# A change to a kernel

A Trainium2 kernel in raw Bass. Each change is traced through the code before it is run; then its result is given, and at the end why.

## The inputs

From the reference program:

~~~python
D_MODEL = 1024
BATCH = 1
SEQ = 1024
DEPTH = 1
DEC_BATCH = 8
DEC_SEQ = 1
PAST_LEN = 1024
PAGE_SIZE = 128
ATTN_HEADS = 16
ATTN_KV_HEADS = 4
HEAD_DIM = 64
ATTN_GROUP = ATTN_HEADS // ATTN_KV_HEADS
WINDOW = 128
ATTN_BLOCK = WINDOW
REL_BUCKETS = 32
REL_MAX_DIST = 128
RWKV_HEAD = 64
RWKV_HEADS = D_MODEL // RWKV_HEAD
RWKV_DIM = RWKV_HEADS * RWKV_HEAD
LORA_W = 64
LORA_A = 64
LORA_G = 128
RWKV_IN = 3 * RWKV_DIM + LORA_W + LORA_A + LORA_G
Q_DIM = ATTN_HEADS * HEAD_DIM
KV_DIM = ATTN_KV_HEADS * HEAD_DIM
IN_TOTAL = Q_DIM + 2 * KV_DIM + RWKV_IN + 2 * D_MODEL
PEER_HEADS = 8
N_KEYS = 128
N_EXPERTS = N_KEYS * N_KEYS
PEER_TOPK = 16
PEER_KEY_DIM = 128
PEER_HALF = PEER_KEY_DIM // 2
PEER_BLOCK = 128
LN_EPS = 1e-5
GN_EPS = 64e-5
DEEPNORM_ALPHA = (2.0 * DEPTH) ** 0.25
DEEPNORM_BETA = (8.0 * DEPTH) ** -0.25
kernel_name = "hybrid_swa_rwkv7_peer_step"
~~~

The reference program's inputs, by name, type and shape:

~~~text
x_prompt: float32 [1, 1024, 1024]
x_sample: float32 [8, 1, 1024]
cache_win_k: float32 [1, 8, 128, 4, 64]
cache_win_v: float32 [1, 8, 128, 4, 64]
state_wkv: float32 [1, 8, 16, 64, 64]
state_shift: float32 [1, 8, 3328]
rel_bias: float32 [32, 16]
w_in: float32 [1, 1024, 6912]
attn_sinks: float32 [1, 16]
w_branch_attn: float32 [1, 1024, 1024]
w_branch_rwkv: float32 [1, 1024, 1024]
w_out: float32 [1, 1024, 1024]
rwkv_mu: float32 [1, 3328]
rwkv_w0: float32 [1, 1024]
rwkv_w_up: float32 [1, 64, 1024]
rwkv_a0: float32 [1, 1024]
rwkv_a_up: float32 [1, 64, 1024]
rwkv_g_up: float32 [1, 128, 1024]
rwkv_k_k: float32 [1, 1024]
rwkv_k_a: float32 [1, 1024]
rwkv_r_k: float32 [1, 1024]
rwkv_lnx_g: float32 [1, 1024]
rwkv_lnx_b: float32 [1, 1024]
ln1_g: float32 [1, 1024]
ln1_b: float32 [1, 1024]
peer_q: float32 [1, 1024, 1024]
peer_keys: float32 [1, 8, 2, 128, 64]
peer_u: float32 [1, 16384, 1024]
peer_v: float32 [1, 16384, 1024]
ln2_g: float32 [1, 1024]
ln2_b: float32 [1, 1024]
~~~

## The kernel

This version passes the check below. Parts that the changes do not touch are left out, as marked.

~~~python
import math
from contextlib import ExitStack, contextmanager
import numpy as np
import concourse.bass as bass
from concourse import mybir
F32 = mybir.dt.float32
U32 = mybir.dt.uint32
ALU = mybir.AluOpType
ACT = mybir.ActivationFunctionType
AX_X = mybir.AxisListType.X
P = 128
DM = 1024
KT = DM // P
NP = 1024
# ... lines 15 to 20 left out
WIN = 128
NB = NP // WIN
NPAIR = NH // 2
# ... lines 24 to 30 left out
T_Q, T_K, T_V, T_XWA, T_XG, T_GA, T_GB, T_PAIR = 0, 8, 10, 12, 13, 14, 22, 30
N_PLAIN = T_PAIR
# ... lines 33 to 38 left out
PH, NKEY, TOPK = 8, 128, 16
SLOTS = PH * TOPK
CAND = [(i, TOPK // (i + 1)) for i in range(TOPK)]
NCAND = sum(n for _, n in CAND)
# ... lines 43 to 46 left out
NFIRST = sum((a1 - a0) * (b1 - b0) for a0, a1, b0, b1 in RUNS_FIRST)
PLACE = [sum(n for _, n in CAND[:a]) + b for a, b in BY_RANK]
assert sorted(PLACE) == list(range(NCAND)) and all((a + 1) * (b + 1) > FIRST8 for a, b in BY_RANK[NFIRST:])
LOW = -3.0e38
EARLY = [0, 1]
FETCHED_1 = [0, 1]
# ... lines 53 to 59 stand in the diff
TGW = 32
NTG = P // TGW
# ... lines 62 to 66 left out
assert NCH * PER_CHUNK < 1 << 24 and STREWN == DENSE[:1]
class Steps:
    def __init__(self, *names):
        self.at = {n: i + 1 for i, n in enumerate(names)}
        self.n = len(names)
        assert len(self.at) == self.n
    def after(self, name, turn=0):
        return turn * self.n + self.at[name]
class Part:
    def __init__(self, tag, t0, n, dec):
        self.tag, self.t0, self.n, self.dec = tag, t0, n, dec
        self.N = n + (NS if dec else 0)
        self.NB, self.NC, self.b0 = n // WIN, n // CL, t0 // WIN
        self.first, self.last = t0 == 0, t0 + n == NP
        self.spans = [(slice(0, n), slice(t0, t0 + n))] + ([(slice(n, self.N), slice(NP, NT))] if dec else [])
        self.ng = 1 if self.N <= 512 else 2
        self.gn = self.N // self.ng
        self.gz = self.gn if self.first else self.gn + 1
        self.z0 = 1 if self.first else 0
        self.x0 = 0 if self.first else t0 - 1
        self.xw = self.ng * self.gz
        self.zw = self.z0 + self.xw
        assert self.gn * self.ng == self.N and self.zw >= 1 + self.N
    def grouped(self, ap):
        return ap.rearrange("p (a b) -> p a b", a=self.ng)
PARTS = [Part("e_", 0, WIN * len(EARLY), True), Part("l_", WIN * len(EARLY), NP - WIN * len(EARLY), False)]
@contextmanager
def signals(nc, tag=""):
    made = []
    def sem(name):
        made.append(nc.alloc_semaphore(tag + name))
        return made[-1]
    yield sem
    nc.clear_and_free_semaphores(made)
# ... lines 101 to 103 left out
class Chooser:
    def __init__(self, nc, T, link, rows=P, heads=PH):
        self.V, self.dve, self.T, self.link, self.n = nc.vector, None, T, link, 0
        self.rows, self.heads, self.at_once = rows, heads, min(2, heads)
# ... lines 108 to 118 left out
    def row(self, n):
        c, x = n // self.heads, n % self.heads
        T = self.T
# ... lines 122 to 141 left out
    def best(self, x):
        T = self.T
        self.best16(T["cand"][:, x, :], T["c2"][:, :], T["fv"][:, x, :], T["fi"][:, x, :])
    def expert_of(self, x):
        V, T, H = self.V, self.T, self.at_once
# ... lines 147 to 191 left out
    def act(self, act, n):
        pass
# ... lines 194 to 199 left out
class Rows:
    def __init__(self, nc, A, sb, sem, blocks, later, h_also, RING, HB, LAG_W, LAG_V, first=None, begun=0):
        self.nc, self.A = nc, A
        self.blocks, self.later, self.hs = blocks, later, blocks + h_also
        self.RING, self.HB, self.LAG_W, self.LAG_V = RING, HB, LAG_W, LAG_V
        self.first, self.c0 = first, 0 if first is None else 1
        self.begun, self.b0 = begun, 1 if begun else 0
        self.NG = SLOTS // 4
        self.NGT = len(blocks) * self.NG
        self.TOTAL = self.NGT + LAG_V + 2
        self.T = A["tiles"]
        self.ring = sb("w_ring", [P, RING, DM])
        self.ln = sb("w_ln", [P, 2, DM])
        self.h = [sb(f"w_h{j}", [P, DM]) for j in range(HB)]
        self.yacc = [sb(f"w_yacc{j}", [P, DM]) for j in range(2)]
        self.dots, self.wts = sb("w_dots", [P, SLOTS]), sb("w_wts", [P, SLOTS])
        self.st, self.ag, self.rs = sb("w_st", [P, 2, 6]), sb("w_ag", [P, 2]), sb("w_rs", [P, 1])
        names = "ln_in used gelu_done var std y_done h_free sc_in scs_read fv_done fe_done idx_done link".split()
        self.S = {n: sem("w_" + n) for n in names}
        self.h_in, self.y_out = ([sem(f"w_{n}{j}") for j in range(2)] for n in ("h_in", "y_out"))
        self.got = [sem(f"w_got{r}") for r in range(RING)]
        self.ch = Chooser(nc, self.T, self.S["link"])
        self.sp_at = self.pool_at = self.act_at = self.dve_at = 0
# ... lines 223 to 227 left out
    def landed(self, q):
        return 16 * (q // self.RING + 1)
# ... lines 230 to 243 left out
    def begin(self, sp, done=0):
# ... lines 245 to 252 left out
    def sp(self, sp, n):
        for g in range(self.sp_at, min(self.sp_at + n, self.TOTAL + 3)):
            b, x = g // self.NG, g % self.NG
# ... lines 256 to 258 left out
                self.store_y(sp, b - 1)
            if g == 0 and self.c0 and self.later[0] is not None:
# ... lines 261 to 267 stand in the diff
    def pool(self, pool, n):
        for g in range(self.pool_at, min(self.pool_at + n, self.NGT + self.LAG_V)):
            if g % self.NG == 0 and g < self.NGT and g // self.NG + self.c0:
                pool.wait_ge(self.S["idx_done"], g // self.NG + self.c0)
# ... lines 272 to 286 left out
    def act(self, act, n):
        S, dots = self.S, self.dots
        for g in range(self.act_at, min(self.act_at + n, self.TOTAL)):
            x = g - 1
            if 0 <= x < self.NGT:
                o = slice(4 * (x % self.NG), 4 * (x % self.NG) + 4)
                act.wait_ge(S["used"], self.u_at(4 * x + 3) + 1)
                act.activation(dots[:, o], dots[:, o], ACT.Gelu).then_inc(S["gelu_done"], 1)
            b, x = g // self.NG, g % self.NG
            if x == self.LAG_V and b:
                act.wait_ge(S["var"], b)
                act.activation(self.rs[:, :], self.rs[:, :], ACT.Sqrt).then_inc(S["std"], 1)
            if x == 28 and b < len(self.blocks) and self.later[b] is not None:
                self.soften(act, b + self.c0, self.later[b])
        self.act_at += n
# ... lines 302 to 311 left out
    def dve(self, dve, n):
        self.ch.dve = dve
        for s in range(self.dve_at, min(self.dve_at + n, 8 * self.TOTAL)):
# ... lines 315 to 318 left out
                self.weights(dve, g - self.LAG_W)
            if x >= 4 and 0 <= g - self.LAG_V < self.NGT:
# ... lines 321 to 327 stand in the diff
    def dot(self, dve, n):
        b, q, s, V, ring = n // SLOTS, self.u_at(n), n % SLOTS, self.nc.vector, self.ring
        if s == 0:
            dve.wait_ge(self.h_in[b % self.HB], 16 * (b // self.HB + 1))
        dve.wait_ge(self.got[q % self.RING], self.landed(q))
        V.tensor_tensor_reduce(ring[:, q % self.RING, :], ring[:, q % self.RING, :], self.h[b % self.HB][:, :], 1.0, 0.0, ALU.mult, ALU.add,
                               self.dots[:, s:s + 1]).then_inc(self.S["used"], 1)
    def weights(self, dve, y):
        o = slice(4 * (y % self.NG), 4 * (y % self.NG) + 4)
# ... lines 337 to 339 left out
    def add(self, dve, n):
# ... lines 341 to 346 left out
        dve.wait_ge(self.got[q % self.RING], self.landed(q))
# ... lines 348 to 364 left out
        S, V = self.S, self.nc.vector
# ... lines 366 to 375 left out
        S, V = self.S, self.nc.vector
# ... lines 377 to 390 left out
def load_keys(sp, A, pt, held, kv_in):
    lo, at = (0, WIN) if pt.first else (pt.t0 - WIN, 0)
    for name, t in (("kT", T_K), ("vT", T_V)):
        sp.dma_start(held[name][:, :, at:], A["zT"][t:t + 2, :, lo:pt.t0 + pt.n].rearrange("t p c -> p t c")).then_inc(kv_in, 16)
# ... lines 395 to 400 stand in the diff
    NBUF = 2
    STEPS_ = pt.NB * UNITS
    SLOTS_ = STEPS_ + 2
    NBL, final, n = pt.NB, pt.last, pt.n
# ... lines 405 to 410 stand in the diff
    assert 0 <= more <= SLOTS_
# ... lines 412 to 417 left out
    assert o == len(left)
# ... lines 419 to 436 left out
    with ExitStack() as ctx:
        xT, ident = A["sb_xT"], A["sb_ident"]
        sb = lambda x, s: ctx.enter_context(nc.sbuf_tensor(pt.tag + x, s, F32))
        psum = lambda x, s: ctx.enter_context(nc.psum_tensor(pt.tag + x, s, F32))
        x0 = pt.t0 - pt.x0
# ... lines 442 to 451 left out
        on = [sb(f"a_on{j}", [P, UN * HD]) for j in range(2)]
# ... lines 453 to 458 left out
        sem = ctx.enter_context(signals(nc, pt.tag))
        tab_in, ones_done, tab_psum, tab_done, tab_out = (sem("p_" + x) for x in ("tab_in", "ones_done", "tab_psum", "tab_done", "tab_out"))
        const_in, x_in, z_psum, z_sbuf = sem("p_const_in"), sem("p_x_in"), sem("p_z_psum"), sem("p_z_sbuf")
        two = lambda x: [sem(f"{x}{j}") for j in range(2)]
        w_in, z_out, q_in, at_out = [sem(f"p_w_in{j}") for j in range(3)], two("p_z_out"), two("a_q_in"), two("a_at_out")
# ... lines 464 to 466 left out
        PER_Z = 16 * len(pt.spans)
        zdec, znat = (sb("p_zdec", [P, NS, N_PLAIN]), sb("p_znat", [P, 2, P])) if pt.dec else (None, None)
        HALF = NS // 2
        assert HALF * N_PLAIN <= P
        zn_out, turned_pe, turned_act = sem("p_zn_out"), sem("p_turned_pe"), sem("p_turned_act")
        N_PRE = (2 if pt.first else 0) + 1
        V0 = 1 if pt.first else 0
        N_V = NBL + 1 - V0
        turned = [(vT, (b + V0) * WIN, t) for b in range(N_V) for t in range(2)] + [(kT, n, t) for t in range(2 if final else 0)]
        WPS = UN * 2 * WIN
# ... lines 477 to 483 stand in the diff
        block = ctx.enter_context(nc.Block())
# ... lines 485 to 502 stand in the diff
                for d, s in ((relb[0:REL_ROWS - 1, :], A["rel_bias"]), (oneh[:, :], A["onehot"])):
# ... lines 504 to 506 left out
                load_bias(sp, A, held, att_in)
# ... lines 508 to 518 stand in the diff
                    sp.wait_ge(tab_out, 16)
# ... lines 520 to 526 stand in the diff
                elif u < N_PLAIN:
                    share = slot_groups * (u + 1 - U0) // (N_PLAIN - U0)
                    bg.sp(sp, share - rows_of)
                    rows_of = share
                    while blocks < NBL and (u - U0 - 1) * NG >= (blocks - 1) * UNITS * len(left) // SLOTS_:
# ... lines 532 to 534 left out
            assert blocks == NBL
            if pt.first:
                sp.wait_ge(const_in, 48)
            if final:
                sp.wait_ge(pre_act, N_PRE_ACT)
                sp.dma_start(A["win_k_p"], knat[:, :]).then_inc(win_out, 16)
# ... lines 541 to 553 stand in the diff
                    mm = pe.matmul(zp[v % 2][:, 0:GN], w[u % 3][:, k, :], xT[:, k, x0 + g * GN:x0 + (g + 1) * GN],
                                   start=(k == 0), stop=(k == KT - 1))
# ... lines 556 to 562 stand in the diff
                    pe.wait_ge(tab_in, 32)
                    pe.wait_ge(ones_done, 1)
                    pe.matmul(tabp, relb[:, :], oneh[:, :], start=True, stop=True).then_inc(tab_psum, 1)
            if pt.first:
# ... lines 567 to 572 left out
            for s in range(SLOTS_):
# ... lines 574 to 598 left out
                if 0 <= m < STEPS_:
                    j, u = m // UNITS, m % UNITS
                    pe.wait_ge(act_done, AC.after(f"cp{m}"))
                    if m >= 1:
                        pe.wait_ge(dve_done, DV.after(f"on{m - 1}"))
# ... lines 604 to 611 left out
                if m >= 0:
                    pe.wait_ge(dve_done, DV.after(f"on{m}"))
                    if m >= 1:
                        pe.wait_ge(act_done, AC.after(f"ac{m - 1}"))
                    for x in range(2):
                        mm = pe.transpose(atp[:, 0, x, :], on[m % 2][:, x * P:(x + 1) * P], ident[:, :])
                    mm.then_inc(pe_done, 1)
# ... lines 619 to 625 stand in the diff
                mm.then_inc(turned_pe, 1)
# ... lines 627 to 636 stand in the diff
                if g < NG - 1:
                    return
# ... lines 639 to 648 stand in the diff
                    act.wait_ge(tab_psum, 1)
                    act.activation(tab[:, :], tabp, ACT.Copy).then_inc(tab_done, 1)
            act.wait_ge(pre_pe, 1)
            for j in range(2):
                w_ = min(WPS, len(turned) * P - j * WPS)
                wv = min(w_, 2 * N_V * P - j * WPS)
                if wv > 0:
                    a = V0 * NKV * HD + j * WPS
                    act.activation(vnat[:, :, :].rearrange("p a b -> p (a b)")[:, a:a + wv], flat[j][:, 0:wv], ACT.Copy).then_inc(pre_act, 1)
                if final and w_ > wv:
                    act.activation(knat[:, :], flat[j][:, wv:w_], ACT.Copy).then_inc(pre_act, 1)
            for s in range(SLOTS_):
                m = s - 1
                if 0 <= m < STEPS_:
# ... lines 663 to 665 left out
                    act.activation(PTs[m % 2][:, :, :, :], ptp[:, :, :, :], ACT.Copy).then_inc(act_done, 1)
# ... lines 667 to 675 left out
                if m >= 0:
# ... lines 677 to 680 left out
                    act.activation(aTs[m % 2][:, :, :], atp[:, 0, :, :], ACT.Copy).then_inc(act_done, 1)
                    act.wait_ge(act_done, AC.after(f"ac{m}"))
                    there = slice(pt.t0 + j * WIN, pt.t0 + (j + 1) * WIN)
                    act.dma_start(A["aT"][2 * u:2 * u + 2, :, there].rearrange("t p c -> p t c"), aTs[m % 2][:, :, :]).then_inc(at_out[m % 2], 16)
                for u, g in end_of[s]:
                    evacuate(u, g)
                if sum(halves[:s + 1]) // 2 > sum(halves[:s]) // 2:
                    bg.act(act, 1)
            if pt.dec:
                act.wait_ge(turned_pe, 1)
                act.activation(znat[0:HALF * N_PLAIN, :, :].rearrange("p a b -> p (a b)"), flat[0][0:HALF * N_PLAIN, 0:2 * P], ACT.Copy).then_inc(turned_act, 1)
                act.wait_ge(turned_act, 1)
                for b in range(NS):
# ... lines 694 to 700 stand in the diff
            if pt.first:
                pool.wait_ge(tab_done, 1)
                pool.dma_start(A["tab"], tab[:, :].unsqueeze(1).broadcast_to([NH, P, 3 * WIN])).then_inc(tab_out, 16)
                pool.wait_ge(tab_out, 16)
            bg.pool(pool, pre_groups + slot_groups)
# ... lines 706 to 750 left out
def project_pairs(nc, A, pt, bg, plan):
# ... lines 752 to 760 left out
    n, N, NG, GN, GZ, ZW, z0, NC = pt.n, pt.N, pt.ng, pt.gn, pt.gz, pt.zw, pt.z0, pt.NC
    NSP = len(pt.spans)
# ... lines 763 to 765 left out
    with ExitStack() as ctx:
        xT, ident, bd = A["sb_xT"], A["sb_ident"], A["sb_bd"]
        sb = lambda n, s: ctx.enter_context(nc.sbuf_tensor(pt.tag + n, s, F32))
        sem = ctx.enter_context(signals(nc, pt.tag))
# ... lines 770 to 784 left out
        D, Dp, Di = lcum, lprev, sb("q_Di", [P, n])
# ... lines 786 to 799 left out
        w_in = [sem(f"q_w_in{j}") for j in range(3)]
# ... lines 801 to 817 left out
        def _(sp):
            for j, t in ((0, T_XWA), (1, T_XG)):
                sp.dma_start(z[j][:, z0:1 + n], A["zT"][t, :, pt.x0:pt.t0 + n]).then_inc(lora_in, 16)
                if dec:
                    sp.dma_start(z[j][:, 1 + n:1 + N], A["zT"][t, :, NP:]).then_inc(lora_in, 16)
            for d, s in ((prm[:, :, :], A["prm"]), (sh[:, :, :], A["shT"]), (mul_[:, :], A["mu_lora"])):
                sp.dma_start(d, s).then_inc(const_in, 16)
            def load(q, p):
                sp.dma_start(w[q][:, :, :], A["w_tiles"][T_PAIR + 3 * p + q]).then_inc(w_in[q], 16)
            def load_up(p):
                sp.dma_start(up[:, :, :], A["up"][p]).then_inc(up_in, 16)
            def store(p):
                sp.wait_ge(act_done, AC.after("g", p))
                for here, there in pt.spans:
                    sp.dma_start(A["gate"][p, :, there], gate[:, here]).then_inc(g_out, 16)
                for name, i in (("alpha", R_ALPHA), ("beta", R_BETA), ("kappa", R_KAPPA), ("rho", R_RHO),
# ... lines 834 to 836 left out
                    if name == "rho":
                        sp.wait_ge(dve_done, DV.after("dend", p))
                        sp.dma_start(A["dend"][p, :, pt.t0 // CL:pt.t0 // CL + NC], dend[:, :]).then_inc(d_out, 16)
# ... lines 840 to 842 left out
                for here, there in pt.spans:
                    sp.dma_start(A["bonus"][p, :, there], bonus[:, here]).then_inc(b_out, 16)
# ... lines 845 to 862 left out
        def _(pe):
# ... lines 864 to 892 left out
            for p in range(NPAIR):
# ... lines 894 to 901 left out
                if p:
                    pe.wait_ge(w_in[1], 16 * p)
                pe.wait_ge(act_done, AC.after("a", p))
                project(Q_PAIR_R, 0, pe_done, lambda: squares(p))
                pe.wait_ge(w_in[2], 16 * p + 16)
# ... lines 907 to 915 left out
                if p + 1 < NPAIR:
                    pe.wait_ge(w_in[0], 16 * p + 16)
# ... lines 918 to 928 left out
        def _(act):
            act.wait_ge(pre_dve, N_LORA)
            act.activation(lora[0][0:HD, :], z[0][0:HD, 1:1 + N], ACT.Tanh).then_inc(pre_act, 1)
            act.activation(lora[1][:, :], z[1][:, 1:1 + N], ACT.Tanh, scale=0.5).then_inc(pre_act, 1)
            act.wait_ge(pre_dve, N_PRE)
            def shift(q, p):
                at = {Q_PAIR_R: 0, Q_PAIR_K: 1, Q_PAIR_V: 2}[q] * NPAIR + p
                act.activation(final[:, at:at + 1], z[q][:, n:n + 1], ACT.Copy).then_inc(final_done, 1)
            def own(q, f, p, mu):
                return act.activation(f[:, :], z[q][:, 1:1 + N], ACT.Copy, scale=rest[:, p, mu:mu + 1])
            def k_evac(p):
                act.wait_ge(k_psum, p + 1)
                act.activation(of_z(0), zp[0][:, :, 0:GZ], ACT.Copy).then_inc(k_sbuf, 1)
# ... lines 942 to 948 left out
            for p in range(NPAIR):
# ... lines 950 to 958 left out
                act.activation(pt.grouped(gate[:, :]), zp[1][:, :, 0:GN], ACT.Copy).then_inc(act_done, 1)
                act.wait_ge(pe_done, PE.after("r", p))
                act.activation(of_z(1), zp[0][:, :, 0:GZ], ACT.Copy).then_inc(act_done, 1)
# ... lines 962 to 975 left out
                act.activation(D[:, :], lcum[:, :], ACT.Exp).then_inc(act_done, 1)
# ... lines 977 to 980 left out
                act.activation(of_z(2), zp[0][:, :, 0:GZ], ACT.Copy).then_inc(act_done, 1)
# ... lines 982 to 988 left out
                if dec:
# ... lines 990 to 992 left out
                    act.activation(rawn[:, :], tp[0][0:NS, 0:3 * P], ACT.Copy).then_inc(act_done, 1)
# ... lines 994 to 996 left out
            if pt.last:
                act.wait_ge(final_psum, 1)
                act.activation(finaln[:, :], sums[0:NLAST, P:2 * P], ACT.Copy).then_inc(final_sbuf, 1)
# ... lines 1000 to 1104 left out
def scan_pairs(nc, A, pt, bg, plan, side):
# ... lines 1106 to 1140 left out
    with ExitStack() as ctx:
        ident, bd, STc = A["sb_ident"], A["sb_bd"], A["sb_STc"]
        sb = lambda n, s: ctx.enter_context(nc.sbuf_tensor(pt.tag + n, s, F32))
        two = lambda n, s: [sb(f"{n}{j}", s) for j in range(2)]
        psum = lambda n, w: ctx.enter_context(nc.psum_tensor(pt.tag + n, [P, w], F32))
        sem = ctx.enter_context(signals(nc, pt.tag))
# ... lines 1147 to 1150 left out
        gate, bonus = (A["tiles"]["scs"][:, i, 0:n] for i in range(2))
# ... lines 1152 to 1160 left out
        ysb, sqy = [y0, y1], A["tiles"]["eq"][:, 0:HT]
# ... lines 1162 to 1188 left out
        def _(sp):
# ... lines 1190 to 1205 left out
            def load_merge(p):
                first = A["sb_first"]
# ... lines 1208 to 1250 left out
        def _(pe):
# ... lines 1252 to 1311 left out
            def turn(p, j, more):
# ... lines 1313 to 1361 left out
        def _(act):
# ... lines 1363 to 1380 left out
            def turn(p, j, more):
# ... lines 1382 to 1413 left out
        def _(dve):
# ... lines 1415 to 1454 left out
            def turn(p, j, more):
# ... lines 1456 to 1497 left out
def merge(nc, A, pt, bg, plan, side):
    N, NG, GN, NSP = pt.N, pt.ng, pt.gn, len(pt.spans)
    with ExitStack() as ctx:
        sb = lambda x, s: ctx.enter_context(nc.sbuf_tensor(pt.tag + x, s, F32))
        sem = ctx.enter_context(signals(nc, pt.tag))
        bT = A["sb_bT"]
        src = [A["sb_aT"], bT]
        first = A["sb_first"]
# ... lines 1506 to 1511 left out
        w_in, product, opened, gated = each("w_in"), each("product"), each("opened"), each("gated")
# ... lines 1513 to 1553 left out
        def _(pe):
            side.turned(pe, by_pair)
            for i in range(KT):
                j, r = i % 2, i // 2
                for x in range(2):
                    if i:
                        pe.wait_ge(w_in[j][x], 16 * (r + j))
# ... lines 1561 to 1615 left out
class NoDecode:
    def banks(self, psum):
# ... lines 1618 to 1624 left out
    def pe(self, pe, p, c):
        pass
    def act(self, act, p):
        pass
# ... lines 1629 to 1636 left out
    def beside(self, pe):
# ... lines 1638 to 1642 left out
class Decode:
    R_, W_, K_, V_, KK_, KKA_ = range(6)
    BH, J = NS * NH, WIN + 1
    def __init__(self, nc, A, pt, ctx, sem):
        self.nc, self.A, self.pt, self.ident = nc, A, pt, A["sb_ident"]
        sb = lambda n, s: ctx.enter_context(nc.sbuf_tensor("d_" + n, s, F32))
        BH, J = self.BH, self.J
        self.DV = Steps("ones", "sink8", "sT0", "sT1", "qk", "self", "s_own", "s_raw", "s", "mx", "ms", "nm", "sd", "den", "rec", "p", "ov",
                        "mu", "mun", "yc", "y2", "var", "tv", "ri", "yn", "b0", "b1", "b2", "b3")
        self.PL = Steps("t0", "h32", "h16", "h8", "h4", "h2", "h1", "Sw", "t1", "S1", "t2", "S2", "t3", "y32", "y16", "y8", "y4", "y2", "y1")
        self.PE = Steps("bias", "sc", "tp", "pT", "o", "yT")
        self.AC = Steps("p", "es", "pT", "oT", "std", "aT")
        self.relb, self.oneh = sb("relb", [REL_ROWS, BH]), sb("oneh", [REL_ROWS, 3 * WIN])
        self.sinks, self.sink8 = sb("sinks", [P, 1]), sb("sink8", [P, 1])
        self.qT, self.oT = sb("qT", [P, KT, NS]), sb("oT", [P, KT, NS])
        self.kc, self.vc, self.S = sb("kc", [P, NS, 2, WIN]), sb("vc", [P, NS, NKV * HD]), sb("S", [P, HD, HD])
        self.qn, self.kn, self.vn = sb("qn", [P, HD]), sb("kn", [P, HD]), sb("vn", [P, HD])
        self.sT, self.s, self.pT = sb("sT", [P, BH]), sb("s", [P, J]), sb("pT", [P, BH])
        small = sb("small", [P, 16])
        self.small = small
        self.mx, self.ms, self.nm, self.sd, self.es, self.sums, self.den, self.own, self.mu, self.var = (small[:, i:i + 1] for i in range(10))
        self.vec, self.tmp = sb("vec", [P, 6, HD]), sb("tmp", [P, HD, HD])
        self.sa, self.y, self.y2 = sb("sa", [P, HD]), sb("y", [P, HD]), sb("y2", [P, HD])
        self.yrow = sb("yrow", [NS, DM])
        self.prm = sb("prm", [P, NPAIR, NPRM])
        self.gate, self.bonus = sb("gate", [P, NPAIR, NS]), sb("bonus", [P, NPAIR, NS])
        names = "att_in own_in rwkv_in y_out y_in caches_out kc_in vc_in S_in prm_in pe_done act_done dve_done pool_done".split()
        self.Q = {n: sem("d_" + n) for n in names}
        self.N_OWN = 5 * NS
    def banks(self, psum):
# ... lines 1673 to 1680 left out
        A, Q = self.A, self.Q
# ... lines 1682 to 1684 left out
        A, Q, zn = self.A, self.Q, self.A["zn"]
# ... lines 1686 to 1702 left out
        A, Q, zn, G, PL = self.A, self.Q, self.A["zn"], self.nc.gpsimd, self.PL
        S, tmp, vec, sa = self.S, self.tmp, self.vec, self.sa
# ... lines 1705 to 1717 left out
        do("t0", G.tensor_tensor(tmp[:, :, :], S[:, :, :], over_v(self.KK_), ALU.mult))
# ... lines 1719 to 1735 left out
    def pe(self, pe, p, c):
        Q, DV, AC, ident = self.Q, self.DV, self.AC, self.ident
        done, halves = Q["pe_done"], [slice(h * HD, (h + 1) * HD) for h in range(2)]
        if (p, c) == (1, 1):
            pe.wait_ge(Q["att_in"], 16 * 4)
            pe.matmul(self.bp, self.relb[:, :], self.oneh[:, WIN - 1:2 * WIN], start=True, stop=True).then_inc(done, 1)
            pe.wait_ge(Q["kc_in"], 16)
        if (1, 1) <= (p, c) <= (2, 0):
            first = 2 * (c - 1) if c else 6
            for b in range(first, first + 2):
                for g in range(2):
                    for h, o in enumerate(halves):
                        mm = pe.matmul(self.sc[h][:, b * KT + 4 * g:b * KT + 4 * g + 4], self.kc[o, b, g, :],
                                       self.qT[o, 4 * g:4 * g + 4, b], start=True, stop=True)
            if first == 6:
                mm.then_inc(done, 1)
        if (p, c) == (3, 0):
            pe.wait_ge(Q["dve_done"], DV.after("sT1"))
            pe.transpose(self.tp, self.sT[:, :], ident[:, :]).then_inc(done, 1)
        if (p, c) == (5, 0):
            pe.wait_ge(Q["dve_done"], DV.after("ov"))
            pe.transpose(self.pp, self.s[:, 0:WIN], ident[:, :]).then_inc(done, 1)
        if p == 6:
            if c == 0:
                pe.wait_ge(Q["act_done"], AC.after("pT"))
                pe.wait_ge(Q["vc_in"], 16)
                by_head = ident[:, :].rearrange("p (b t h) -> p h t b", b=NS, t=KT, h=2)
                for h, o in enumerate(halves):
                    pe.matmul(self.op[o, :].rearrange("p (t b) -> p t b", b=NS), self.vn[:, :], by_head[:, h], start=True, stop=False)
            for b in range(2 * c, 2 * c + 2):
                for g in range(2):
                    for h, o in enumerate(halves):
                        kv, at = 2 * g + h, b * NH + 8 * g + h
                        dst = self.op[o, :].rearrange("p (t b) -> p t b", b=NS)[:, 4 * g:4 * g + 4, b]
                        mm = pe.matmul(dst, self.vc[:, b, kv * HD:(kv + 1) * HD], self.pT[:, at:at + 7:2], start=False, stop=(b == NS - 1 and g == 1))
            if c == 3:
                mm.then_inc(done, 1)
    def act(self, act, p):
        Q, DV, PE, AC = self.Q, self.DV, self.PE, self.AC
        done = Q["act_done"]
        if p == 3:
            act.wait_ge(Q["dve_done"], DV.after("sd"))
            act.activation(self.s[:, :], self.s[:, :], ACT.Exp, bias=self.nm, scale=HD ** -0.5, accum_out=self.sums).then_inc(done, 1)
            act.activation(self.es, self.sd, ACT.Exp).then_inc(done, 1)
        if p == 5:
            act.wait_ge(Q["pe_done"], PE.after("pT"))
            act.activation(self.pT[:, :], self.pp, ACT.Copy).then_inc(done, 1)
        if p == 6:
            act.wait_ge(Q["pe_done"], PE.after("o"))
            act.activation(self.oT[:, :, :], self.op.rearrange("p (t b) -> p t b", b=NS), ACT.Copy).then_inc(done, 1)
            act.wait_ge(Q["dve_done"], DV.after("tv"))
            act.activation(self.var, self.var, ACT.Sqrt).then_inc(done, 1)
# ... lines 1788 to 1818 left out
    def place(self, act, aT):
        act.wait_ge(self.Q["act_done"], self.AC.after("oT"))
        act.activation(aT[:, :, self.pt.n:], self.oT[:, :, :], ACT.Copy).then_inc(self.Q["act_done"], 1)
# ... lines 1822 to 1846 left out
    def beside(self, pe):
# ... lines 1848 to 1859 left out
def fronts(nc, A, tag, blocks, picks, strewn, scat, ahead, last, last_q, few=False, begun=None, dec_rows=False):
# ... lines 1861 to 1866 left out
    with ExitStack() as ctx:
        ident = A["sb_ident"]
        sb = lambda n, s, d=F32: ctx.enter_context(nc.sbuf_tensor(tag + n, s, d))
        sem = ctx.enter_context(signals(nc, tag))
        psum = lambda n, w: ctx.enter_context(nc.psum_tensor(tag + n, [P, w], F32))
# ... lines 1872 to 1880 left out
        T = A["tiles"]
# ... lines 1882 to 1887 left out
        stage = [A["sb_share"][:, j * NKEY * TGW:(j + 1) * NKEY * TGW].rearrange("p (i t) -> p i t", t=TGW) for j in range(2)] if scat else None
        if strewn:
# ... lines 1890 to 1895 stand in the diff
                 "d_dot d_gelu d_w d_sum d_y d_var d_std d_done d_ln_in d_h_in d_out few_fv few_fe few_done few_out few_in few_read begun_in strewn_done strewn_out").split()
        S = {n: sem("f_" + n) for n in names}
        g_out = A["g_out"]
        x_in, h_out = ([sem(f"f_{n}{j}") for j in range(2)] for n in ("x_in", "h_out"))
        d_got, d_hb_in = ([sem(f"f_{n}{j}") for j in range(NS if dec_rows else 0)] for n in ("d_got", "d_hb_in"))
        if few:
# ... lines 1902 to 1918 left out
        def _(sp):
            def load(i):
                if i >= 2:
                    sp.wait_ge(S["mixed"], i - 1)
                sp.dma_start(mTb[i % 2][:, :, :], A["mT"][:, :, blocks[i] * P:(blocks[i] + 1) * P].rearrange("t p c -> p t c")).then_inc(m_in[i % 2], 16)
            def load_h(i):
# ... lines 1925 to 1927 left out
                sp.dma_start(h[i % 2][:, :], A["x_pad"][blocks[i]]).then_inc(x_in[i % 2], 16)
# ... lines 1929 to 1942 left out
            load(1)
# ... lines 1944 to 1946 left out
            if dec_rows:
# ... lines 1948 to 1953 stand in the diff
                if t >= 3:
# ... lines 1955 to 1991 left out
            n_ahead += last(sp, S["ahead_in"])
            sp.wait_ge(S["q_psum"], NF)
# ... lines 1994 to 1999 stand in the diff
                if c == 0:
# ... lines 2001 to 2064 left out
            def beside(a, q):
# ... lines 2066 to 2084 left out
                    token_sums()
            for k in range(NSC):
# ... lines 2087 to 2092 stand in the diff
                pool.wait_ge(S["few_in"], 32)
                pool.wait_ge(S["const_in"], 16 * (KT + 1))
# ... lines 2095 to 2112 left out
        def _(act):
# ... lines 2114 to 2116 left out
            def turned(i):
# ... lines 2118 to 2120 left out
                act.activation(hT_of(i), tqps[:, :].rearrange("p (a b) -> p a b", b=P), ACT.Copy).then_inc(S["hT_done"], 1)
            def query(i):
# ... lines 2123 to 2125 left out
                act.activation(qT[:, :, :].rearrange("p a b -> p (a b)"), tqps[:, :], ACT.Copy).then_inc(S["q_done"], 1)
            def scores(i, c):
# ... lines 2128 to 2130 left out
                act.activation((T["scs"] if i < direct else sco)[:, c, :], sps[:, :], ACT.Copy).then_inc(S["sc_done"], 1)
# ... lines 2132 to 2139 left out
            def weigh(k, q):
                if q == 0:
                    act.wait_ge(S["idx_psum"], k + 1)
                    act.activation(byslot[:, 3, :], gps[0][:, 2 * P:3 * P], ACT.Copy, scale=-1.0).then_inc(S["away_done"], 1)
                    act.activation(byslot[:, 0:3, :].rearrange("p a b -> p (a b)"), gps[0][:, 0:3 * P], ACT.Copy).then_inc(S["byslot_done"], 1)
# ... lines 2145 to 2159 left out
            def evacuate(k, q):
# ... lines 2161 to 2167 left out
                act.activation(stage[u % 2][:, :, o:o + PER].rearrange("p i t -> p t i"),
                               gps[q % 2][:, :].rearrange("p (t i) -> p t i", t=PER), ACT.Copy).then_inc(S["g_done"], 1)
# ... lines 2170 to 2174 left out
            def beside(k, q):
# ... lines 2176 to 2203 left out
            for k in range(NSC):
                if k:
                    deviation(UP + k)
                for q in range(TURNS):
# ... lines 2208 to 2210 left out
                    if dec_rows and k == 0 and q == 9:
                        act.wait_ge(S["d_var"], 1)
# ... lines 2213 to 2218 stand in the diff
        def _(dve):
            V = nc.vector
# ... lines 2221 to 2226 left out
            def norm(i):
                hi = h[i % 2]
                dve.wait_ge(S["mixed"], i + 1)
                if i:
                    dve.wait_ge(x_in[i % 2], 16 * (i // 2 + i % 2))
# ... lines 2232 to 2242 left out
            def choose(k, x):
# ... lines 2244 to 2252 left out
                if x == 26:
# ... lines 2254 to 2264 left out
                    if k < NST:
                        chunk = T["fi"][:, :, :].rearrange("p a b -> p (a b)")
                        at, here = T["ef"][:, :, :].rearrange("p a b -> p (a b)"), T["iota"][:, NKEY + NCAND:NKEY + NCAND + 1]
# ... lines 2268 to 2379 left out
def experts(nc, A):
    RING = 10
    PERC = len(FETCHED_2) * SLOTS // 4 // NCH
    with ExitStack() as ctx:
        ident = A["sb_ident"]
        sb = lambda n, s, d=F32: ctx.enter_context(nc.sbuf_tensor(n, s, d))
        sem = ctx.enter_context(signals(nc))
        psum = lambda n, w: ctx.enter_context(nc.psum_tensor(n, [P, w], F32))
# ... lines 2388 to 2404 left out
        S = {n: sem("x_" + n) for n in names}
# ... lines 2406 to 2411 left out
        before = lambda e: 1 if e % 2 and e // 2 < PERC else 0
        behind = lambda k: len(range(CH // 2 + k, PERC, ND))
        assert sum(before(e) for e in range(CH)) + sum(behind(k) for k in range(ND)) == PERC
# ... lines 2415 to 2486 left out
        def _(act):
            def moments(k):
                one = slice(k, k + 1)
                act.wait_ge(S["v_psum"], ND * (NCH - 1) + k + 1)
                act.activation(acc[:, k, :], vps[k][:, :], ACT.Copy, accum_out=nm3[:, one]).then_inc(S["moments"], 1)
                act.wait_ge(S["moments"], 3 * k + 1)
                act.activation(nm3[:, one], nm3[:, one], ACT.Copy, scale=-1.0 / DM).then_inc(S["moments"], 1)
# ... lines 2494 to 2498 left out
            act.activation(scaled_ident[:, :], ident[:, :], ACT.Copy, scale=ALPHA).then_inc(S["ident_done"], 1)
# ... lines 2500 to 2547 left out
def program(nc, A, phases=99):
# ... lines 2549 to 2556 stand in the diff
        return 1
    def u_ahead(sp, sem):
# ... lines 2559 to 2564 left out
        return CH // QUAD
    none_ahead = lambda sp, sem: 0
# ... lines 2567 to 2576 stand in the diff
    def mixed(pt, bg, plan, c4, c5, side):
        with ExitStack() as c3:
            n, N, W = pt.n, pt.N, KT * P
            kept = c3.enter_context(nc.sbuf_tensor(pt.tag + "c_kept", [P, max((N_RW + 6) * n, KT * N + 2 * W + 2 * N)], F32))
            A["sb_kept"], A["sb_aT"] = kept, kept[:, 0:KT * N].rearrange("p (k x) -> p k x", k=KT)
            A["sb_first"] = {"w": [kept[:, KT * N + x * W:KT * N + (x + 1) * W].rearrange("p (k x) -> p k x", k=KT) for x in range(2)],
                             "g": [kept[:, KT * N + 2 * W + x * N:KT * N + 2 * W + (x + 1) * N] for x in range(2)]}
            with ExitStack() as c2:
                A["sb_powers"] = c2.enter_context(nc.sbuf_tensor(pt.tag + "c_powers", [P, 4 * n], F32, side="right"))
                scan_pairs(nc, A, pt, bg, plan, side)
            A["sb_wo"] = c4.enter_context(nc.sbuf_tensor(pt.tag + "c_wo", [P, KT, DM], F32, side="right"))
            A["sb_mT0"] = c5.enter_context(nc.sbuf_tensor(pt.tag + "c_mT0", [P, KT, P], F32, side="right"))
# ... lines 2589 to 2594 stand in the diff
        held = lambda n, s, d=F32: ctx.enter_context(nc.sbuf_tensor(n, s, d))
        A["sb_ident"], A["sb_bd"], A["sb_eye2"] = held("c_ident", [P, P]), held("c_bd", [P, P]), held("c_eye2", [P, HD])
        A["sb_STc"] = held("c_STc", [P, NPAIR, HD])
        A["sb_big"] = held("c_big", [P, KT * max(pt.xw for pt in PARTS)])
# ... lines 2599 to 2601 left out
        A["tiles"] = choice_tiles(lambda n, s, d=F32: held("k_" + n, s, d))
# ... lines 2603 to 2630 left out
        A[name] = nc.dram_tensor("s_" + name, shape, F32).ap()
# ... lines 2632 to 2637 left out
def layouts(x):
# ... lines 2639 to 2648 left out
    pair = []
# ... lines 2650 to 2654 left out
    tiles = lambda m: np.ascontiguousarray(m.reshape(KT, P, -1, P).transpose(2, 1, 0, 3))
# ... lines 2656 to 2663 left out
        "w_tiles": tiles(w[:, cols]),
# ... lines 2665 to 2672 left out
    for pt in PARTS:
# ... lines 2674 to 2721 left out
    A = {n: nc.dram_tensor(n, a.shape, mybir.dt.from_np(a.dtype), kind="ExternalInput").ap() for n, a in arrays.items()}
    for n, shape in _OUTS:
        A[n] = nc.dram_tensor(n, shape, F32, kind="ExternalOutput").ap()
# ... lines 2725 to 2731 left out
~~~

## The check

Each version is built for the chip and then run in the instruction-level simulator with its race detector on. The run must end, and the outputs must be finite and agree with the reference within bounds. A version can fail by a data race, a semaphore race, a deadlock, NaN or inf, wrong values, a read of memory that it has not written, or a refusal by the build. The simulator fills memory that was never written with NaN and refuses most reads of bytes that still belong to an earlier tile. The race detector takes semaphore waits and drains, with what follows from them, as order. Queue order serves between TensorE's matmuls and transposes, except in the row-tile case below; on another engine it does not order a compute instruction's write after an earlier compute instruction's read, whatever the distance. It also counts as data races, when nothing orders them, two engines on one PSUM bank and 32-partition quadrant, reads included; two matmuls from different row tiles of one tiling mode into one bank and quadrant; and two Pool instructions in which different Q7 cores both read or both write the same 16 partitions, the cores being counted from each operand's start partition. A wait on an engine's compute instruction covers its earlier compute instructions. Most reads of SBUF or PSUM bytes last written under another tensor's name are refused, padding included.

## Change 1, to the kernel above

~~~diff
--- before.py
+++ after.py
@@ -53,7 +53,8 @@
 DENSE = [2, 3, 4]
 STREWN = DENSE[:1]
 FETCHED_2 = [5, 6, 7]
-BEGUN, FEW_AT = 16, 7
+BEGUN, FEW_AT = 20, 7
+AHEAD = 3
 ND = len(DENSE)
 CH = 8
 NCH = NKEY // CH
@@ -261,7 +262,7 @@
                 self.load_scores(sp, 1, self.later[0])
             if x == 20 and b + 1 < len(self.blocks) and self.later[b + 1] is not None:
                 self.load_scores(sp, b + 1 + self.c0, self.later[b + 1])
-        self.sp_at += n
+        self.sp_at += n; print("S", self.sp_at, n, end=" ")
     def stored(self, sp):
         for j in range(2):
             sp.wait_ge(self.y_out[j], 16 * len(range(j, len(self.blocks), 2)))
@@ -321,7 +322,7 @@
                 self.add(dve, 4 * (g - self.LAG_V) + x - 4)
             if x == 7:
                 self.rest(dve, g // self.NG, g % self.NG)
-        self.dve_at += n
+        self.dve_at += n; print("D", self.dve_at/8, n, end=" ")
     def mark(self, dve, ins, s, v):
         ins.then_inc(s, 1)
         dve.wait_ge(s, v)
@@ -395,6 +396,58 @@
 def load_bias(sp, A, held, att_in):
     src = bass.AP(A["tab"].tensor, WIN - 1, [[3 * WIN - 1, P], [P * 3 * WIN, NH], [1, 2 * WIN]])
     sp.dma_start(held["bias"][:, :, :], src).then_inc(att_in, 16)
+class NoTiles:
+    def load(self, sp):
+        pass
+    def pe(self, pe, x_in):
+        pass
+    def act(self, act):
+        pass
+    def landed(self, sp):
+        pass
+class FirstTiles:
+    def __init__(self, A, pt, sb, sem, banks):
+        self.A, self.pt, self.banks = A, pt, banks
+        self.w = A["next_w"]
+        self.xT = A["sb_big"][:, 0:KT * pt.xw].rearrange("p (k x) -> p k x", k=KT)
+        self.z = [sb(f"t_z{j}", [P, pt.N]) for j in range(2)]
+        self.w_in, self.w_next, self.z_psum, self.z_sbuf = sem("t_w_in"), sem("t_w_next"), sem("t_z_psum"), sem("t_z_sbuf")
+        self.z_out = [sem(f"t_z_out{j}") for j in range(2)]
+        assert len(pt.spans) == 1 and AHEAD <= 3 and pt.gn <= 512
+    def load(self, sp):
+        for u in range(AHEAD):
+            sp.dma_start(self.w[u][:, :, :], self.A["w_tiles"][u]).then_inc(self.w_in, 16)
+    def pe(self, pe, x_in):
+        pt = self.pt
+        x0 = pt.t0 - pt.x0
+        pe.wait_ge(x_in, 16)
+        pe.wait_ge(self.w_in, 16 * AHEAD)
+        for u in range(AHEAD):
+            for g in range(pt.ng):
+                v = pt.ng * u + g
+                if v >= 2:
+                    pe.wait_ge(self.z_sbuf, v - 1)
+                for k in range(KT):
+                    mm = pe.matmul(self.banks[v % 2][:, 0:pt.gn], self.w[u][:, k, :], self.xT[:, k, x0 + g * pt.gn:x0 + (g + 1) * pt.gn],
+                                   start=(k == 0), stop=(k == KT - 1))
+                mm.then_inc(self.z_psum, 1)
+    def act(self, act):
+        pt, A = self.pt, self.A
+        here, there = pt.spans[0]
+        for u in range(AHEAD):
+            for g in range(pt.ng):
+                v = pt.ng * u + g
+                act.wait_ge(self.z_psum, v + 1)
+                if u >= 2 and g == 0:
+                    act.wait_ge(self.z_out[u % 2], 16 * (u // 2))
+                act.activation(self.z[u % 2][:, g * pt.gn:(g + 1) * pt.gn], self.banks[v % 2][:, 0:pt.gn], ACT.Copy).then_inc(self.z_sbuf, 1)
+            act.wait_ge(self.z_sbuf, v + 1)
+            act.dma_start(self.w[u][:, :, :], A["w_tiles"][u + AHEAD]).then_inc(self.w_next, 16)
+            act.dma_start(A["zT"][u, :, there], self.z[u % 2][:, here]).then_inc(self.z_out[u % 2], 16)
+    def landed(self, sp):
+        sp.wait_ge(self.w_next, 16 * AHEAD)
+        for j in range(2):
+            sp.wait_ge(self.z_out[j], 16 * len(range(j, AHEAD, 2)))
 def project_attend(nc, A, pt, bg, plan):
     UN = 4
     UNITS = NH // UN
@@ -405,6 +458,10 @@
     NG, GN, N = pt.ng, pt.gn, pt.N
     LAST_Q = T_V + 2
     U0 = LAST_Q + (4 if pt.first else 3)
+    U1 = 0 if pt.first else AHEAD
+    W1 = U1 + 3 if U1 else 0
+    assert U1 % 3 == 0
+    made = lambda j, u: len(range(U1 + (j - U1) % 2, u, 2))
     Q_AT, BIAS_AT, KV_AT = T_Q + KT + 2, T_Q + KT + 4, LAST_Q + 2
     left = [(u, g) for u in range(U0, N_PLAIN) for g in range(NG)]
     more = len(left) - SLOTS_
@@ -477,7 +534,7 @@
         N_PRE_ACT = (2 if 2 * N_V * P > WPS else 1) + (1 if final else 0)
         flat = [scp[:, :, :].rearrange("p a b -> p (a b)"), ptp[:, :, :, :].rearrange("p a b c -> p (a b c)")]
         assert len(turned) * P <= 2 * WPS and GN <= 512
-        pre_groups = sum(plan["groups"](u) for u in range(U0))
+        pre_groups = sum(plan["groups"](u) for u in range(U1, U0))
         halves = [plan["slot"](s) for s in range(SLOTS_)]
         slot_groups = sum(halves) // 2
         assert sum(halves) % 2 == 0
@@ -485,18 +542,17 @@
         @block.sync
         def _(sp):
             def load(u):
-                if u >= 3:
-                    sp.wait_ge(z_psum, NG * (u - 2))
+                if u >= U1 + 3:
+                    sp.wait_ge(z_psum, NG * (u - 2 - U1))
                 sp.dma_start(w[u % 3][:, :, :], A["w_tiles"][u]).then_inc(w_in[u % 3], 16)
             def load_q(j):
                 sp.dma_start(q[j % NBUF][:, :, :], A["zT"][T_Q:T_Q + KT, :, pt.t0 + j * WIN:pt.t0 + (j + 1) * WIN]
                              .rearrange("t p c -> p t c")).then_inc(q_in[j % NBUF], 16)
-            load(0)
             if pt.first:
+                load(0)
                 sp.dma_start(xT[:, :, :], A["xT_" + pt.tag]).then_inc(x_in, 16)
-            load(1)
-            load(2)
-            if pt.first:
+                load(1)
+                load(2)
                 sp.dma_start(ident[:, :], A["ident"]).then_inc(const_in, 16)
                 sp.dma_start(A["sb_bd"][:, :], A["bd"]).then_inc(const_in, 16)
                 sp.dma_start(A["sb_eye2"][:, :], A["eye2"]).then_inc(const_in, 16)
@@ -508,11 +564,11 @@
             sp.dma_start(sinks[:, :], A["sinks"]).then_inc(sink_in, 16)
             sp.dma_start(pen[:, :], A["pen"]).then_inc(sink_in, 16)
             blocks, rows_of = NBUF, 0
-            for u in range(3, N_PLAIN + 2):
+            for u in range(U1 + 3, N_PLAIN + 2):
                 load(u)
                 if u == Q_AT:
                     for j in range(2):
-                        sp.wait_ge(z_out[j], PER_Z * (KT // 2))
+                        sp.wait_ge(z_out[j], PER_Z * made(j, KT))
                 if Q_AT <= u < Q_AT + NBUF:
                     load_q(u - Q_AT)
                 if u == BIAS_AT and pt.first:
@@ -520,7 +576,7 @@
                     load_bias(sp, A, held, att_in)
                 if u == KV_AT:
                     for j in range(2):
-                        sp.wait_ge(z_out[j], PER_Z * (LAST_Q // 2))
+                        sp.wait_ge(z_out[j], PER_Z * made(j, LAST_Q))
                     load_keys(sp, A, pt, held, kv_in)
                 if u < U0:
                     bg.sp(sp, plan["groups"](u))
@@ -541,13 +597,13 @@
                 sp.dma_start(A["win_v_p"], vnat[:, NBL, :]).then_inc(win_out, 16)
                 sp.wait_ge(win_out, 32)
             for j in range(2):
-                sp.wait_ge(w_in[j], 16 * (N_PLAIN // 3 + 1))
+                sp.wait_ge(w_in[j], 16 * len(range(W1 + j, N_PLAIN + 2, 3)))
         @block.tensor
         def _(pe):
             def unit(u, g):
-                v = NG * u + g
-                if g == 0:
-                    pe.wait_ge(w_in[u % 3], 16 * (u // 3) + 16)
+                v = NG * (u - U1) + g
+                if g == 0 and u >= W1:
+                    pe.wait_ge(w_in[u % 3], 16 * len(range(W1 + u % 3, u + 1, 3)))
                 if v >= 2:
                     pe.wait_ge(z_sbuf, v - 1)
                 for k in range(KT):
@@ -556,7 +612,7 @@
                 mm.then_inc(z_psum, 1)
             if pt.first:
                 pe.wait_ge(x_in, 16)
-            for u in range(U0):
+            for u in range(U1, U0):
                 for g in range(NG):
                     unit(u, g)
                 if pt.first and u == 3:
@@ -619,7 +675,7 @@
                 for u, g in end_of[s]:
                     unit(u, g)
             if pt.dec:
-                pe.wait_ge(z_sbuf, NG * N_PLAIN)
+                pe.wait_ge(z_sbuf, NG * (N_PLAIN - U1))
                 for x in range(2):
                     mm = pe.transpose(flat[0][0:HALF * N_PLAIN, x * P:(x + 1) * P],
                                       zdec[:, x * HALF:(x + 1) * HALF, :].rearrange("p b u -> p (b u)"), ident[:, :])
@@ -627,10 +683,10 @@
         @block.scalar
         def _(act):
             def evacuate(u, g):
-                j, v = u % 2, NG * u + g
+                j, v = u % 2, NG * (u - U1) + g
                 act.wait_ge(z_psum, v + 1)
-                if u >= 2 and g == 0:
-                    act.wait_ge(z_out[j], PER_Z * (u // 2))
+                if u >= U1 + 2 and g == 0:
+                    act.wait_ge(z_out[j], PER_Z * made(j, u))
                 if pt.dec:
                     act.activation(zdec[:, :, u], zp[v % 2][:, n:N], ACT.Copy)
                 act.activation(z[j][:, g * GN:(g + 1) * GN], zp[v % 2][:, 0:GN], ACT.Copy).then_inc(z_sbuf, 1)
@@ -639,10 +695,10 @@
                 act.wait_ge(z_sbuf, v + 1)
                 for here, there in pt.spans:
                     act.dma_start(A["zT"][u, :, there], z[j][:, here]).then_inc(z_out[j], 16)
-            for u in range(U0):
+            for u in range(U1, U0):
                 for g in range(NG):
                     evacuate(u, g)
-                if u == 2:
+                if u == U1 + 2:
                     bg.begin_act(act)
                 bg.act(act, plan["groups"](u))
                 if pt.first and u == 3:
@@ -694,7 +750,7 @@
                     act.dma_start(A["zn"][b, 0:N_PLAIN, :], znat[b % HALF * N_PLAIN:(b % HALF + 1) * N_PLAIN, b // HALF, :]).then_inc(zn_out, 16)
                 act.wait_ge(zn_out, 16 * NS)
             for j in range(2):
-                act.wait_ge(z_out[j], PER_Z * (N_PLAIN // 2))
+                act.wait_ge(z_out[j], PER_Z * made(j, N_PLAIN))
                 act.wait_ge(at_out[j], 16 * len(range(j, STEPS_, 2)))
         @block.gpsimd
         def _(pool):
@@ -1890,6 +1946,7 @@
             at_u, at_gate = sb("f_at_u", [P, SLOTS], U32), sb("f_at_gate", [P, PH, TOPK])
         fps, tqps, sps = psum("f_fps", 1024), psum("f_tqps", 1024), psum("f_sps", 1024)
         gps = [psum(f"f_gps{j}", 512) for j in range(2)]
+        tiles = FirstTiles(A, PARTS[1], sb, sem, gps) if few else NoTiles()
         m_in = [sem(f"f_m_in{j}") for j in range(2)]
         names = ("const_in iota_in ln_in mixed h0_done var_done std_done h_done hT_psum hT_done q_psum q_done sc_psum "
                  "sc_done sc_out ahead_in sc_in scs_read fv_done fe_done idx_done idx_psum byslot_done away_done one_done two_done g_psum g_done link "
@@ -1948,6 +2005,7 @@
                 for to, kept in ((A["sb_didx"], A["d_idx"]), (A["sb_dgate"], A["d_gate"])):
                     sp.dma_start(to[:, :], kept.rearrange("(t h) r -> (h r) t", t=NS), allow_slow_non_contiguous=True).then_inc(S["few_in"], 16)
             n_ahead = ahead(sp, S["ahead_in"])
+            tiles.load(sp)
             if few:
                 sp.dma_start(A["G"][:, :, 0:NTG * CH * TGW], A["zeros"].unsqueeze(0).broadcast_to([NCH, P, NTG * CH * TGW])).then_inc(A["zeroed"], 16)
             def load_token(t):
@@ -1994,6 +2052,7 @@
             n_ahead += last_q(sp, S["ahead_in"])
             if n_ahead:
                 sp.wait_ge(S["ahead_in"], 16 * n_ahead)
+            tiles.landed(sp)
         @block.tensor
         def _(pe):
             def mix(i, c):
@@ -2087,6 +2146,7 @@
                 for q in range(TURNS):
                     scatter(k, q)
                     beside(UP + k, q)
+            tiles.pe(pe, S["ahead_in"])
         @block.gpsimd
         def _(pool):
             if dec_rows:
@@ -2213,6 +2273,7 @@
                         act.activation(d_rs[0:NS, :], d_rs[0:NS, :], ACT.Sqrt).then_inc(S["d_std"], 1)
                     beside(k, q)
                 evacuate(k, TURNS - 1)
+            tiles.act(act)
             for j in range(2):
                 act.wait_ge(h_out[j], 16 * len(range(j, NF, 2)))
         @block.vector
@@ -2549,8 +2610,8 @@
     none = NoRows()
     nothing = {"groups": lambda u: 0, "slot": lambda s: 0, "pair": lambda p: 0, "turn": 0, "act": lambda c: 0, "dve0": lambda c: 0, "dve1": lambda c: 0,
                "lead": 0, "group": lambda i: 0, "rest": 0}
-    beside = {"groups": lambda u: 1 if 3 <= u < 13 and u != 10 else 0, "slot": lambda s: 2 if s % 7 == 3 else 1,
-              "pair": lambda p: 0 if p == NPAIR - 1 else 2 if p % 2 else 1, "turn": 3, "act": lambda c: 1 if c in (3, 7, 11) else 0,
+    beside = {"groups": lambda u: 1 if 5 <= u < 15 and u != 10 else 0, "slot": lambda s: 1,
+              "pair": lambda p: 0 if p == NPAIR - 1 else 1 if p in (2, 6) else 2, "turn": 3, "act": lambda c: 1 if c in (3, 7, 11) else 0,
               "dve0": lambda c: 1, "dve1": lambda c: 1, "lead": 1, "group": lambda i: 0 if i == KT - 1 else 1 if i % 2 else 2, "rest": 20}
     def x_ahead(sp, sem):
         sp.dma_start(wide(PARTS[1].xw), A["xT_l_"]).then_inc(sem, 16)
@@ -2567,10 +2628,15 @@
     wide = lambda width: A["sb_big"][:, 0:KT * width].rearrange("p (k x) -> p k x", k=KT)
     def trunk(pt, bg, plan, c4, c5):
         A["sb_xT"] = wide(pt.xw)
+        ring = lambda c, name, **on: [c.enter_context(nc.sbuf_tensor(f"{name}{j}", [P, KT, P], F32, **on)) for j in range(3)]
         with ExitStack() as c1:
-            A["sb_w"] = [c1.enter_context(nc.sbuf_tensor(pt.tag + f"c_w{j}", [P, KT, P], F32)) for j in range(3)]
+            A["sb_w"] = ring(c1, "e_c_w") if pt.first else A["next_w"]
             project_attend(nc, A, pt, bg, plan)
             project_pairs(nc, A, pt, bg, plan)
+        if pt.first:
+            A["next_w"] = ring(c0, "l_c_w", side="right")
+        else:
+            c0.close()
         A["sb_bT"] = wide(pt.N)
         with ExitStack() as c1:
             mixed(pt, bg, plan, c4, c5, Decode(nc, A, pt, c1, c1.enter_context(signals(nc, pt.tag))) if pt.dec else NoDecode())
@@ -2589,6 +2655,7 @@
             A["sb_h0"] = c5.enter_context(nc.sbuf_tensor(pt.tag + "c_h0", [P, DM], F32, side="right"))
             merge(nc, A, pt, bg, plan, side)
     with ExitStack() as ctx:
+        c0 = ExitStack()
         A["passed"] = ctx.enter_context(nc.semaphore("c_passed"))
         A["g_out"] = [ctx.enter_context(nc.semaphore(f"c_g_out{j}")) for j in range(2)]
         A["zeroed"] = ctx.enter_context(nc.semaphore("c_zeroed"))
~~~

### Trace

1. Hunks in order.
- Constants: `BEGUN` goes 16 to 20, and `AHEAD = 3` is new.
- `Rows.sp` and `Rows.dve` gain build-time `print` calls.
- New classes `NoTiles` and `FirstTiles`: SBUF `t_z0/1`, semaphores `t_w_in`, `t_w_next`, `t_z_psum`, `t_z_sbuf`, `t_z_out0/1`, banks `gps[0/1]`, DRAM `zT[0:3]`.
- `project_attend`: `U1`, `W1`, `made`; units start at `U1`, and the counts of `z_psum`, `z_sbuf`, `w_in`, `z_out` shift.
- `fronts`: `tiles.load`, `.landed`, `.pe`, `.act`, active when `few`.
- `beside` plan: groups 5..14, slots all 1, pairs redistributed.
- `trunk`: the second part's weight ring is allocated early, on the right side, under `c0`.

2. Prints. `self.sp_at += n; print(...)` emits no instruction. `self.dve_at/8` is only printed. Nothing on the chip changes.

3. `FirstTiles` shapes. PARTS[1] has t0=256, n=N=768, ng=2, gn=384, gz=385, xw=770, x0=255, one span. The asserted 384 <= 512 holds, so one output is 1536 B in a 2 KiB bank. `x0 = pt.t0 - pt.x0` is 1, so the moving slices are columns 1:385 and 385:769 of 770. The store is `z[:, 0:768]` to `zT[u, :, 256:1024]`, sizes equal. fp32 matmul into PSUM and a ScalarE Copy from PSUM to SBUF are legal.

4. `FirstTiles` order, v = 0..5.
- PE waits `w_in` 48 for three loads of 16 each, the full total, so no partial count can pass.
- v=0 and v=1 go to different banks. v=2 waits `z_sbuf` >= 1, so the evacuation of v=0 is over; v=5 waits 4, so v=3 is over. Act at v=1 reads bank 1 while PE fills bank 0; the PSUM page of the Trainium skill makes the collision unit bank by quadrant, so these two are apart.
- Act at u=0 has waited `z_psum` 2 before `act.dma_start(self.w[0]...)`, so PE has finished reading w[0]. At u=2 it has waited 6.
- The store at u waits `z_sbuf` v+1, covering both halves. At u=2, `z_out[0]` >= 16 covers the store from z[0] before it is overwritten.
- `landed` waits `w_next` 48, `z_out[0]` 32 (u=0, 2) and `z_out[1]` 16 (u=1), all final totals.

5. `pe.wait_ge(x_in, 16)` on `S["ahead_in"]`: could another DMA meet this? `x_ahead` issues one DMA on that semaphore and returns 1. `last` and `last_q` also receive it. If they are `none_ahead` in the `few` call, 16 is the only count. The call lines are left out, so this point stays open; what is printed gives no second increment in that call.

6. `gps` before `tiles.pe`. PE's first two products wait on no reader of `gps`. The printed readers are `weigh` and `evacuate`, inside `for k in range(NSC)`. The call's arguments are left out. `few` belongs to the earlier fronts, the one that zeroes G for later scattering, so there should be no scatter before it. No printed line shows an unordered reader.

7. Who writes the new operands: `w[u]` is written under the `l_c_w` names by SP before PE reads. `xT` is a view of the same `sb_big` that `x_ahead` fills. `A["next_w"]` is set in the first `trunk`, ahead of the fronts. `c0` is assigned in `program` before `trunk` is called.

8. `project_attend`, first part: U1=W1=0. `made(0,8)`=4 and `made(1,8)`=4, the old KT//2. `made(1,5)`=2, the old 5//2. The closing `w_in` count is len(range(0,32,3))=11 and len(range(1,32,3))=11, the old 30//3+1. Loads still go 0, x, 1, 2. Identical behaviour.

9. Second part: U1=3, W1=6, NG=2.
- Units 3, 4, 5 read w[0..2], loaded before the previous block ended under `landed`; no `w_in` wait is needed.
- load(6) waits `z_psum` 2*(6-5)=2, the end of unit 3, which used w[0]. PE at u=6 waits `w_in[0]` 16*len(range(6,7,3))=16. At u=9 PE waits 32. Middle u=20: w[2], range(8,21,3) gives 5 loads (8,11,14,17,20). Last load 31: z_psum 2*26=52, the end of unit 28, the last user of w[1].
- The closing waits are 9 loads on each of w[0] (6..30) and w[1] (7..31). w[2] ends at 29, which PE waited for.
- `z_out`: u=5 waits `made(1,5)`=1 (unit 3). At Q_AT=10, `made(0,8)`=2 (4,6) and `made(1,8)`=3 (3,5,7); load(10) itself needs unit 7 finished on PE, and act then stores it without waiting on SP. At KV_AT=14 the counts for 12 are 4 and 5. The total over 30 is 13 and 14.
- Could later stores fill these counts early? A second store on z[j] is issued only after act waits for every earlier one, so one is outstanding per semaphore.

10. Plan counts. Groups 5..14 without 10 make 9, as 3..12 without 10 did. SLOTS_=26, halves sum 26, even, 13 groups against 15 before. Pairs: 2,2,1,2,2,2,1 = 12 against 10. The total stays at 34. `begin_act` comes at u==5, just before act's first group.

11. Does SP match? Its loop is `range(U1 + 3, ...)`, from 6, so `groups(5)`=1 is never issued by SP, while act and pool (`pre_groups` over 3..14) count 9. SP gets 8+13=21 here and trails by one from then on. Does this starve anyone? Of the printed triggers, `x == 20` is index 20, inside the first 21; act's soften comes at x==28, later. After the pairs SP is at 33, the others at 34. Nothing printed is awaited within one group of its issue. The scan adds 1 lead and about 3 per pair, the merge 11, and then `rest` 20, clipped at `TOTAL+3` = 64+LAG_V+5. SP reaches about 86, enough unless LAG_V exceeds 17. So the lag looks like slack being used, not a hang. Lines 256 to 258, with the h loads, are left out.

12. `BEGUN` 20: the choice steps begun ahead in the first fronts must end where `Rows` goes on with them. Those lines are left out. Nothing printed contradicts 20.

13. Space and nesting. The ring's 12 KiB replaces the second part's own ring in its projections, and it newly overlaps the first part's small mixing stage (n=256) and the fronts, along with 6 KiB of `t_z`. `c0` is on the right below `wo` and `mT0` of the first part, and closes before the second part's are allocated. The total cannot be formed from the printed lines.

14. Weighing. The riskiest new access is act's refill of `w[u]`, closed by `act.wait_ge(self.z_psum, v + 1)`, with `sp.wait_ge(self.w_next, 16 * AHEAD)` guarding the next reader. The remaining risks, ranked, are SP's missing group (a hang), the larger `BEGUN`, then space. None is shown to fail by the printed lines, so a pass is the forecast.

Verdict before the run: it passes the check (chance of passing: 66 in 100).

### Result

The version deadlocked.

~~~text
DeadlockException: Deadlock detected!
simulate(): machine quiescent with 41 timeline(s) still parked — deadlock:
  Core 0: PE waits for DVE, DVE waits for SP, SP waits for PE.
  Core 0: PE is stuck at I-13212 (Matmult, kernel.py:933): l_q_
~~~

## Trying a fix

Step 11 found it: `groups(5)` is counted by `pre_groups` but skipped by SP's loop from 6. In `l_q_`, DVE reaches group index 32 in pair 5; SP reaches it in pair 6, likely behind the stuck PE product I-13212. SP needs that group back.

~~~diff
--- before.py
+++ after.py
@@ -565,4 +565,5 @@
             sp.dma_start(pen[:, :], A["pen"]).then_inc(sink_in, 16)
             blocks, rows_of = NBUF, 0
+            bg.sp(sp, sum(plan["groups"](u) for u in range(U1, U1 + 3)))
             for u in range(U1 + 3, N_PLAIN + 2):
                 load(u)
~~~

SP now issues 1 + 8 + 13 = 22 groups before the pairs, the count of the other queues, and reaches group index 32 in pair 5 with DVE. The first part adds zero groups. Group 0 now precedes `load(6)`, but units 3 to 5 already hold their tiles, so PE and ScalarE can reach `begin_act`. Left-out waits and `BEGUN` at 20 could still hide a second fault, though the matched counts weigh for a pass. Chance of passing: 82 in 100.

The patched version passed the check.

The pass bears out SP's missing group as the fault, and the added call cures it; it does not show which wait closed the cycle, and the patched version was not run on a chip. DVE's arrival in pair 5 and SP's place behind PE were guesses at left-out lines. The change is kept whole. The price is that SP takes group 0 before `load(6)`; taking it just after that load, inside the loop, is another place.

## Why change 1 failed

The rule comes from the code: the engines that run background groups take them from one plan, and each takes its share over its own range of units, so these ranges should cover the same nonzero groups, unless no wait can reach into the difference. Before the change SP started at 3, and so did the first nonzero group; the units that SP's loop left out had none.

A chip would likely hang too: the debugging page of the Trainium skill lists unsatisfiable semaphore waits as a cause of hangs.

The trace in hindsight. Step 11 found the missing group, then dismissed it: "Nothing printed is awaited within one group of its issue". But `dot` has `if s == 0:` before a wait on `self.h_in[b % self.HB]`, a load awaited at each block's first group. The lines that issue this load are left out, so the lag could not be called harmless.

The counts had to be carried pair by pair. The calls that take groups inside the pairs are left out; if each queue takes `plan["pair"](p)` groups in pair `p`, then after pair 5 SP has taken 32 groups against 33. `NG` is 32, so the lag then falls on the boundary between the blocks. Step 11 compared totals after all pairs and the triggers at 20 and 28. It also relied on later groups, which cannot help an SP that is already blocked.

Step 10's "The total stays at 34" holds for act and Pool but not for SP, which had 33.

Of the other risks in step 14, `BEGUN` 20 and the space are unchanged in the patched version, which passed.

To carry over. When a change moves the start of one engine's loop over a shared work plan, sum the plan over each engine's own range and compare the running counts wherever one engine waits for work that another issues with a group, block boundaries included, since a lag of one group can close a cycle of waits.
